# A change to a kernel

A Trainium2 kernel in Tile. Each change is traced through the code before it is run; then its result is given, and at the end why.

## The inputs

From the reference program:

~~~python
D_MODEL = 1024
BATCH = 1
SEQ = 2048
DEPTH = 2
N_A_LAYERS = DEPTH // 2
N_B_LAYERS = DEPTH - N_A_LAYERS
SSM_EXPAND = 2
D_INNER = SSM_EXPAND * D_MODEL
SSM_HEAD_DIM = 64
SSM_HEADS = D_INNER // SSM_HEAD_DIM
SSM_GROUPS = 4
SSM_STATE = 128
CONV_WIDTH = 4
CHUNK = 256
CONV_DIM = D_INNER + 2 * SSM_GROUPS * SSM_STATE
SSM_IN_DIM = D_INNER + CONV_DIM + SSM_HEADS
MLA_HEADS = 16
QK_NOPE = 64
QK_ROPE = 32
V_HEAD = 64
Q_LORA = 384
KV_LORA = 256
ROPE_BASE = 10000.0
Q_BLOCK = 128
MLA_IN_DIM = Q_LORA + MLA_HEADS * V_HEAD
EPS = 1e-6
kernel_name = "yoco_mamba2_mla_hybrid"
~~~

The reference program's inputs, by name, type and shape:

~~~text
x: float32 [1, 2048, 1024]
positions: int32 [1, 2048]
g_pre: float32 [2, 1024]
ssm_w_in: float32 [1, 1024, 5152]
ssm_conv_w: float32 [1, 4, 3072]
ssm_conv_b: float32 [1, 3072]
ssm_dt_bias: float32 [1, 32]
ssm_A_log: float32 [1, 32]
ssm_D: float32 [1, 32]
ssm_g_out: float32 [1, 2048]
ssm_w_out: float32 [1, 2048, 1024]
kv_g_in: float32 [1024]
kv_w_down: float32 [1024, 288]
kv_g_latent: float32 [256]
kv_w_up: float32 [256, 2048]
mla_w_in: float32 [1, 1024, 1408]
mla_g_q: float32 [1, 384]
mla_w_uq: float32 [1, 384, 1536]
mla_w_out: float32 [1, 1024, 1024]
g_final: float32 [1024]
~~~

## The kernel

This version passes the check below. Parts that the changes do not touch are left out, as marked.

~~~python
from contextlib import ExitStack
from itertools import zip_longest
import numpy as np
import concourse.bass as bass
import concourse.tile as tile
from concourse import mybir
from concourse._compat import with_exitstack
F32 = mybir.dt.float32
F32R = mybir.dt.float32r
BF16 = mybir.dt.bfloat16
F16 = mybir.dt.float16
I32 = mybir.dt.int32
AF = mybir.ActivationFunctionType
ALU = mybir.AluOpType
AX = mybir.AxisListType
PSUM = bass.MemoryType.PSUM
DRAM = bass.MemoryType.DRAM
P = 128
T = 2048
D = 1024
DI = 2048
G = 4
H = 32
NH = 16
EPS = 1e-6
TB = 512
NB = T // TB
KD = D // P
NEG = -1.0e30
WRAW = 3
# ... lines 31 to 50 stand in the diff
INV = [
    1.0, 0.5623413324356079, 0.3162277638912201, 0.17782793939113617,
    0.10000000149011612, 0.05623413249850273, 0.03162277489900589, 0.017782794311642647,
    0.009999999776482582, 0.005623413249850273, 0.003162277629598975, 0.0017782794311642647,
    0.0010000000474974513, 0.000562341301701963, 0.0003162277571391314, 0.00017782794020604342,
]
PACKED = (("ident", P), ("triu", P), ("mask", P), ("g0", KD), ("go", 16), ("cw", 96), ("cb", 24),
          ("g1", KD), ("gk", KD), ("gkl", 2), ("gqs", 3), ("inv", 1),
          ("dtb", H), ("ea", H), ("Dsk", H))
PACK = sum(n for _, n in PACKED)
C1, C2, C3 = 6.28125, 1.93500518798828125e-3, 3.01991598196e-7
class Net:
    def __init__(self, tc, a):
        self.tc, self.nc, self.a = tc, tc.nc, a
        self.n = 0
        self.raws, self.turn = ["y", "Xd"], False
    def name(self, s):
        self.n += 1
        return f"{s}_{self.n}"
    def t(self, pool, tag, shape, dt=F32, bufs=None):
        return pool.tile(shape, dt, name=self.name(tag), tag=tag, bufs=bufs)
    def mm3(self, out, l_hi, l_lo, r_hi, r_lo, start, stop):
        mm = self.nc.tensor.matmul
        mm(out, l_hi, r_hi, start=start, stop=False)
        mm(out, l_hi, r_lo, start=False, stop=False)
        mm(out, l_lo, r_hi, start=False, stop=stop)
    def sweep(self, nk, banks, weights, product, evacuate):
        ni, w = len(banks), {}
        order = [(k, i) for i in range(ni) for k in (0, 1)]
        order += [(k, i) for k in range(2, nk - 2) for i in range(ni)]
        order += [(k, i) for i in range(ni) for k in (nk - 2, nk - 1)]
        for n, (k, i) in enumerate(order):
            if k not in w:
                w[k] = weights(k)
            product(banks[i], k, i, w[k], k == 0, k == nk - 1)
            if k == nk - 1:
                evacuate(banks[i], i)
            if n % ni == ni - 1:
                yield
    def split(self, hi, lo, src, scale=None):
        nc = self.nc
        if scale is None:
            nc.scalar.activation(hi, src, AF.Copy)
            nc.vector.tensor_tensor(lo, src, hi.bitcast(F32), ALU.subtract)
        else:
            nc.scalar.activation(hi, src, AF.Copy, scale=scale)
            nc.vector.scalar_tensor_tensor(lo, src, scale, hi.bitcast(F32), ALU.mult, ALU.subtract)
    def pair16(self, hi, lo, src, scale=1.0):
        self.nc.scalar.activation(hi, src, AF.Copy, scale=scale)
        self.nc.vector.scalar_tensor_tensor(lo, src, scale, hi, ALU.mult, ALU.subtract)
    def raw(self, late):
        if not late:
            return self.t(self.wp, "wraw", [P, TB], bufs=WRAW)
        self.raws = self.raws[::-1]
        return self.t(self.sp, self.raws[0], [P, TB], bufs=2)
    def wunit(self, src, n, scale=None, late=False):
        with self.tc.high_priority(AHEAD):
            raw = self.raw(late)
            self.nc.sync.dma_start(raw[:, :n], src)
            if late:
                self.turn = not self.turn
                w = [self.t(self.sp, f"st{2 * self.turn + i}", [P, TB], F32R, bufs=1) for i in range(2)]
# ... lines 113 to 119 left out
        ps = self.t(self.pp, "tr", [P, TB], bufs=4)
# ... lines 121 to 131 left out
    def w_in(self, kind, g, k):
# ... lines 133 to 135 left out
        c0 = (2 - kind) * DI + g * 512
        return w[:, c0:c0 + 512]
    def scan(self, g, kinds, place, hold=False):
        nc = self.nc
        ss = self.t(self.sm, "ss", [P, 3, 4], bufs=2)
        for kind in kinds:
            per = 4 if kind == 0 else 2
            for i in range(KD // per):
                x = place(kind)
                n = D // per
                for j in range(per):
# ... lines 147 to 149 left out
                    if hold:
                        self.held[kind, g, per * i + j] = d
                junk = self.t(self.sp, "yt", [P, D], BF16, bufs=2)
                nc.scalar.activation(junk, x, AF.Square, accum_out=ss[:, kind, i:i + 1])
                yield
            if kind == 0:
                nc.vector.tensor_tensor(ss[:, 0, 0:1], ss[:, 0, 0:1], ss[:, 0, 1:2], ALU.add)
            else:
                nc.vector.tensor_reduce(ss[:, kind, 0:1], ss[:, kind, :], AX.X, ALU.add)
        lo, hi = kinds[0], kinds[-1] + 1
        self.powers(ss[:, lo:hi, 0], hi - lo, self.up[:, g, lo:hi], self.down[:, g, lo:hi])
        nc.vector.tensor_scalar(self.down[:, g, lo:hi], self.down[:, g, lo:hi], self.xdown, None, ALU.mult)
        if hi == 3:
            nc.vector.tensor_scalar(self.half[:, g:g + 1], self.down[:, g, 2:3], 0.5, None, ALU.mult)
        yield
    def wpair(self, b, kind, g, k, w):
        if k in w:
            return w.pop(k)
        nc, n = self.nc, 256 if kind == 0 else 512
        with self.tc.high_priority(AHEAD):
            u = self.t(self.wp, "wsp", [P, 2, 2, n], F16, bufs=WSP)
            d = self.wi_d[kind][g, k // 2]
            if b == 0:
                for j in range(2):
                    raw = self.held.pop((kind, g, k + j), None)
                    if raw is None:
# ... lines 176 to 178 left out
                    self.pair16(u[:, j, 0], u[:, j, 1], raw, self.up[:, g, kind:kind + 1])
# ... lines 180 to 184 left out
    def rsqrt(self, pool, ms, n):
        v = self.nc.vector
        x = self.t(pool, "rsx", [P, 4])[:, :n]
        v.tensor_scalar(x, ms, EPS, None, ALU.add)
# ... lines 189 to 191 left out
        v.tensor_scalar(y.bitcast(I32), b, -1, 0x5F3759DF, ALU.mult, ALU.add)
        for _ in range(3):
# ... lines 194 to 198 left out
            v.scalar_tensor_tensor(y2, q, 1.5, y, ALU.add, ALU.mult)
            y = y2
        return y
    def rows_rms(self, tiles, junk, width):
        nc = self.nc
        ms = self.t(self.sm, "ms", [P, 4])
        for i, (x, j) in enumerate(zip(tiles, junk)):
            nc.scalar.activation(j, x, AF.Square, scale=float(width) ** -0.5,
                                 accum_out=ms[:, i:i + 1])
        return self.rsqrt(self.sm, ms[:, :len(tiles)], len(tiles))
    def transposed(self, tiles, k, tag="tr"):
        ps = self.t(self.pp, tag, [P, TB], bufs=4)
        for i, x in enumerate(tiles):
            self.nc.tensor.transpose(ps[:, i * P:(i + 1) * P], x[:, k * P:(k + 1) * P], self.ident)
        return ps
    def constants(self, cp):
        nc, a = self.nc, self.a
# ... lines 216 to 221 stand in the diff
            at += n
    def layer_constants(self, cp):
        nc, a = self.nc, self.a
        nc.sync.dma_start(self.pack, a["c_pack"])
        wdt = self.t(self.wp, "wraw", [P, TB], bufs=WRAW)[:, :KD * H]
        nc.sync.dma_start(wdt.rearrange("p (k c) -> p k c", k=KD),
                          a["ssm_w_in"][:, DI + 3072:].rearrange("(k p) c -> p k c", p=P))
        self.ones_r = cp.tile([P, P], F32R, name="ones")
        self.ones = self.ones_r.bitcast(F32)
        nc.vector.memset(self.ones, 1.0)
        self.halo = cp.tile([P, 24, 3], F32, name="halo")
        nc.vector.memset(self.halo, 0.0)
# ... lines 234 to 239 stand in the diff
        self.xdown = cp.tile([P, 1], F32, name="xdown")
        self.dtdown = cp.tile([P, 1], F32, name="dtdown")
        ss = self.t(self.sm, "ss", [P, 3, 4], bufs=2)[:, 0, :2]
        junk = self.t(self.sp, "yt", [P, D], BF16, bufs=2)
        nc.scalar.activation(junk[:, :KD], self.g0, AF.Square, accum_out=ss[:, 0:1])
        nc.scalar.activation(junk[:, :KD * H], wdt, AF.Square, accum_out=ss[:, 1:2])
        up, down = (self.t(self.sm, n, [P, 2], bufs=1) for n in ("up0", "down0"))
        self.powers(ss, 2, up, down)
        nc.vector.tensor_scalar(self.xdown, down[:, 0:1], 32.0, None, ALU.mult)
        nc.vector.tensor_scalar(self.dtdown, down[:, 1:2], self.xdown, None, ALU.mult)
        nc.vector.tensor_scalar(self.g0, self.g0, up[:, 0:1], 1.0 / 32, ALU.mult, ALU.mult)
        self.pair16(self.wdt[:, :, 0], self.wdt[:, :, 1], wdt.rearrange("p (k c) -> p k c", k=KD), up[:, 1:2])
        nc.vector.tensor_scalar(self.cw, self.cw, 0.5, None, ALU.mult)
        nc.vector.tensor_scalar(self.cb, self.cb, 0.5, None, ALU.mult)
        nc.vector.tensor_scalar(self.gqs, self.gqs, 96.0 ** -0.5, None, ALU.mult)
# ... lines 255 to 260 stand in the diff
            early = ExitStack()
            self.hh = early.enter_context(tc.tile_pool(name="hh", bufs=8, side="right"))
            self.wp = ctx.enter_context(tc.tile_pool(name="wp", bufs=4))
            self.sp = ctx.enter_context(tc.tile_pool(name="sp", bufs=2))
            cp = ctx.enter_context(tc.tile_pool(name="fc", bufs=1))
            self.fd = ctx.enter_context(tc.tile_pool(name="fd", bufs=2, space=DRAM))
            self.mamba(cp)
            self.mla(early)
    def mamba(self, cp):
        nc = self.nc
        self.state = [None] * G
        self.xn, self.xT, self.dtv, self.conv, self.sz, self.yT, self.rr, self.hs = {}, {}, {}, {}, {}, {}, {}, {}
        items = [(b, g) for b in range(NB) for g in range(G)]
        self.load_x(0, self.a["x"][0:TB])
        self.layer_constants(cp)
        self.held = {}
        first = [self.t(self.sp, "big", [P, D], bufs=2) for _ in range(2)]
        first += [self.t(self.hh, "hs", [P, D], bufs=4) for _ in range(4)]
        first += [self.t(self.sp, "yT", [P, D], bufs=4) for _ in range(4)]
        def later(kind):
            return self.t(self.hh, "hx", [P, D], bufs=4)
        def together(*parts):
            for group in zip_longest(*parts):
                yield
        hold = self.scan(0, (0,), lambda kind: first.pop(0), True)
        rest = self.scan(0, (1, 2), lambda kind: first.pop(0), True)
        ahead = self.scan(1, (0, 1, 2), later)
        for part in (hold, self.prep(0, self.g0), rest, self.steps(0), together(self.xbc(0, 0), ahead),
                     together(self.zgate(0, 0), ahead)):
            for _ in part:
                pass
        for n, (b, g) in enumerate(items):
            parts, total = [], 0
            if n:
                parts.append(self.outp(*items[n - 1]))
                total += 8
            if n + 1 < len(items):
                parts += [self.xbc(*items[n + 1]), self.zgate(*items[n + 1])]
                total += 24
            else:
                parts.append(self.mla_gate(0, 0))
                total += 8
            if b == 0 and g < 2:
                parts.append(self.scan(g + 2, (0, 1, 2), later))
                total += 11
            if g == G - 2 and b + 1 < NB:
                self.load_x(b + 1, self.a["x"][(b + 1) * TB:(b + 2) * TB])
                parts += [self.prep(b + 1, self.g0), self.steps(b + 1)]
                total += 3
            elif g == G - 2:
                self.load_x(NB, self.h_d[0:TB])
                parts += [self.prep(NB), self.value_scale()]
                total += 6
            scan, done, step = self.ssd(b, g), 0, 0
            for part in parts:
                for _ in part:
                    step += 1
                    while done * total < 20 * step and done < 20:
                        next(scan, None)
                        done += 1
            for _ in scan:
                pass
        self.tail = self.outp(*items[-1])
    def value_scale(self):
        nc, v = self.nc, self.nc.vector
        for n in range(2):
            cs = slice(1024 + n * 512, 1536 + n * 512)
            raw = [self.t(self.wp, "wraw", [P, TB], bufs=WRAW) for _ in range(2)]
# ... lines 329 to 331 left out
                nc.scalar.activation(u[:, k], raw[k], AF.Abs, scale=self.gkl[:, k:k + 1])
            yield
            ps = self.t(self.pp, "tr", [P, TB], bufs=4)
            for k in range(2):
                nc.tensor.matmul(ps, self.ones_r, u[:, k], start=k == 0, stop=k == 1)
            x = self.t(self.sp, "cacc", [P, TB], bufs=2)
            v.tensor_scalar(x, ps, TINY, None, ALU.max)
            e = self.t(self.sp, "craw", [P, TB], I32, bufs=3)
            v.tensor_scalar(e, x.bitcast(I32), 23, None, ALU.logical_shift_right)
# ... lines 341 to 347 stand in the diff
                nc.gpsimd.tensor_tensor(raw[k], raw[k], f.bitcast(F32), ALU.mult)
                nc.sync.dma_start(self.wv_d[k * P:(k + 1) * P, n * 512:(n + 1) * 512], raw[k])
            yield
    def load_x(self, b, src, tag="hx"):
        nc = self.nc
        self.xn[b] = xs = [self.t(self.hh, tag, [P, D], bufs=4) for _ in range(4)]
        for i in range(4):
            nc.sync.dma_start(xs[i], src[i * P:(i + 1) * P, :])
        r = self.rows_rms(xs, [self.t(self.sp, "yt", [P, D], BF16, bufs=2) for _ in xs], D)
        parts = 4 if b == 0 else 1
        for c in range(parts):
            for i, x in enumerate(xs):
                v = x[:, c * D // parts:(c + 1) * D // parts]
                if parts > 1 and i == 3:
                    nc.scalar.activation(v, v, AF.Copy, scale=r[:, i:i + 1])
                else:
                    nc.vector.tensor_scalar(v, v, r[:, i:i + 1], None, ALU.mult)
    def prep(self, b, gain=None, tag="tr", each=4):
        xs = self.xn.pop(b)
        self.xT[b] = []
        for k in range(KD):
            ps = self.transposed(xs, k, tag)
            if gain is None:
                u = self.t(self.xq, "xT", [P, 2, TB], F32R, bufs=8)
                self.split(u[:, 0, :], u[:, 1, :], ps)
            else:
                u = self.t(self.xq, "xT", [P, 2, TB], F16, bufs=8)
                self.pair16(u[:, 0, :], u[:, 1, :], ps, gain[:, k:k + 1])
            self.xT[b].append(u)
            if k % each == each - 1:
                yield
    def xbc(self, b, g):
        nc, xT = self.nc, self.xT[b]
        outs = []
        for kind, chans, tag, bufs in ((0, [16 + g, 20 + g], "BC", 4), (1, [4 * g + j for j in range(4)], "xs", 8)):
            banks, made = [self.t(self.pp, "mm", [P, TB], bufs=4) for _ in chans], {}
            def weights(k):
                return self.wpair(b, kind, g, k, made)
            def product(bank, k, i, w, start, stop):
                s = slice(i * P, (i + 1) * P)
                self.mm3(bank, w[0][:, s], w[1][:, s], xT[k][:, 0, :], xT[k][:, 1, :], start, stop)
            def evacuate(bank, i):
# ... lines 390 to 392 left out
                nc.scalar.activation(raw[:, 3:], bank, AF.Copy, scale=self.down[:, g, kind:kind + 1])
                nc.gpsimd.tensor_copy(self.halo[:, ch, :], raw[:, TB:TB + 3])
                acc = self.t(self.sp, "cacc", [P, TB], bufs=2)
                wk = [self.cw[:, 4 * ch + k:4 * ch + k + 1] for k in range(4)]
                nc.scalar.activation(acc, raw[:, 0:TB], AF.Identity, scale=wk[0], bias=self.cb[:, ch:ch + 1])
                for k in range(1, 4):
                    nc.vector.scalar_tensor_tensor(acc, raw[:, k:k + TB], wk[k], acc, ALU.mult, ALU.add)
                o = self.t(self.sp, tag, [P, TB], bufs=bufs)
                nc.scalar.activation(o, acc, AF.Tanh)
                nc.vector.scalar_tensor_tensor(o, o, 1.0, acc, ALU.add, ALU.mult)
                outs.append(o)
            yield from self.sweep(KD, banks, weights, product, evacuate)
        self.conv[b, g] = outs
    def zgate(self, b, g):
        nc, xT = self.nc, self.xT[b]
        banks, out, made = [self.t(self.pp, "mm", [P, TB], bufs=4) for _ in range(4)], [], {}
        def weights(k):
            return self.wpair(b, 2, g, k, made)
        def product(bank, k, i, w, start, stop):
            s = slice(i * P, (i + 1) * P)
# ... lines 413 to 420 left out
    def outp(self, b, g):
# ... lines 422 to 427 left out
        for n in range(2):
            banks = [self.t(self.pp, "mm", [P, TB], bufs=4) for _ in range(4)]
# ... lines 430 to 450 left out
    def steps(self, b):
        nc, v, xT = self.nc, self.nc.vector, self.xT[b]
        ps = self.t(self.pp, "tr", [P, TB], bufs=4)
# ... lines 454 to 460 left out
        ps = self.t(self.pp, "tr", [P, TB], bufs=4)
# ... lines 462 to 464 left out
        both = ps[:, 0:8 * H].rearrange("p (c n h) -> p c n h", c=4, n=2)
# ... lines 466 to 475 left out
        nc.scalar.activation(e, e, AF.Exp, scale=-1.0)
# ... lines 477 to 488 left out
        ps = self.t(self.pp, "tr", [P, TB], bufs=4)
# ... lines 490 to 494 left out
        nc.scalar.activation(ecum, cum, AF.Exp, scale=-1.0)
        nc.scalar.activation(dec, ps[:, P:2 * P], AF.Exp, scale=-1.0)
        v.tensor_tensor(wend, ps[:, P:2 * P], cum, ALU.subtract)
        nc.scalar.activation(wend, wend, AF.Exp, scale=-1.0)
# ... lines 499 to 504 left out
    def ssd(self, b, g):
# ... lines 506 to 521 left out
        for c in range(4):
            s = slice(c * P, (c + 1) * P)
            h0 = c * H + g * 8
            def heads(x):
                return x[:, h0:h0 + 8].unsqueeze(2).to_broadcast([P, 8, 64])
            first = b == 0 and c == 0
            last = b == NB - 1 and c == 3
# ... lines 529 to 571 left out
            if not last:
                pst = self.t(self.pp, "tr", [P, TB], bufs=4)
                self.mm3(pst, Bt[:, 0], Bt[:, 1], Xp[:, 0], Xp[:, 1], True, True)
                if first:
                    st = self.state[g] = self.t(self.sp, f"st{g}", [P, TB], bufs=1)
                    v.tensor_copy(st, pst)
                else:
                    st = self.state[g]
# ... lines 580 to 603 left out
        bufs = {"big": 2, "yT": 4}.get(tag, 1)
        return self.t(self.sp, tag, [P, 2, TB], dt, bufs=bufs)
    def mla(self, early):
# ... lines 607 to 610 left out
        for b in range(NB):
            last = b == NB - 1
# ... lines 613 to 616 left out
            kv = self.mla_kv_down(b, tables)
# ... lines 618 to 677 left out
    def token_gemm(self, xT, w, width, tag):
        banks = [self.t(self.pp, tag, [P, TB], bufs=4) for _ in range(4)]
# ... lines 680 to 704 left out
    def mla_kv_down(self, b, tables):
        nc, a = self.nc, self.a
        banks = self.token_gemm(
# ... lines 708 to 720 left out
    def mla_cq(self, b):
        w_in = self.a["mla_w_in"]
        banks = self.token_gemm(
            self.xT[NB + b],
            lambda k: self.wunit(w_in[k * P:(k + 1) * P, 0:384], 384, self.g1[:, k:k + 1]), 384, "tr")
        nrm, _ = self.latent(banks, 384, 384)
# ... lines 727 to 731 left out
    def mla_gate(self, b, n):
        nc, v, xT, t0, c0 = self.nc, self.nc.vector, self.xT[NB + b], b * TB, 384 + n * 512
        banks = [self.t(self.pp, "mm" if n == 0 else "tr", [P, TB], bufs=4) for _ in range(4)]
        def weights(k):
            return self.wunit(self.a["mla_w_in"][k * P:(k + 1) * P, c0:c0 + 512], 512, self.g1[:, k:k + 1], b + n > 0)
        def product(bank, k, i, w, start, stop):
            s = slice(i * P, (i + 1) * P)
            self.mm3(bank, w[0][:, s], w[1][:, s], xT[k][:, 0, :], xT[k][:, 1, :], start, stop)
        def evacuate(bank, i):
            sz = self.t(self.sp, "xs", [P, TB], bufs=8)
            nc.scalar.activation(sz, bank, AF.Tanh, scale=0.5)
            v.scalar_tensor_tensor(sz, sz, 1.0, bank, ALU.add, ALU.mult)
            r0 = n * 512 + i * P
            (nc.sync if b == NB - 1 else nc.gpsimd).dma_start(self.gate_d[r0:r0 + P, t0:t0 + TB], sz)
        yield from self.sweep(KD, banks, weights, product, evacuate)
    def mla_up(self, b, tables):
        nc, a, cT, t0 = self.nc, self.a, self.cT, b * TB
        def bank(tag):
            return self.t(self.pp, tag, [P, TB], bufs=4)
        def chan(xT, u, i, tag):
            ps, s = bank(tag), slice(i * P, (i + 1) * P)
            for k, x in enumerate(xT):
                self.mm3(ps, u[k][0][:, s], u[k][1][:, s], x[0], x[1], k == 0, k == len(xT) - 1)
# ... lines 755 to 759 left out
        def groups():
            for n in UPS:
                if n < 4:
                    w, c = (a["kv_w_up"], n * 512) if n < 2 else (self.wv_d, (n - 2) * 512)
                    yield n, [self.wunit(w[k * P:(k + 1) * P, c:c + 512], 512) for k in range(2)]
                else:
                    c = (n - 4) * 512
                    yield n, [self.wunit(a["mla_w_uq"][k * P:(k + 1) * P, c:c + 512], 512) for k in range(3)]
        todo = groups()
        ahead = next(todo)
        while ahead:
            (n, w), ahead = ahead, next(todo, None)
            qT = self.qT
            for i in range(2 if n == 6 else 4):
                r0 = n % 2 * 512 + i * P
                if n < 2:
                    out(chan(cT, w, i, "tr"), self.kn_d[r0:r0 + P])
                elif n < 4:
                    ps, s = bank("tr"), slice(i * P, (i + 1) * P)
                    for k in range(2):
                        self.mm3(ps, cT[k][0][:, s], cT[k][1][:, s], *w[k], k == 0, k == 1)
                    u = self.ev(F16).rearrange("p a b -> p (a b)")
                    uv = u.rearrange("p (h s d) -> p h s d", h=8, s=2)
                    self.pair16(uv[:, :, 0, :], uv[:, :, 1, :], ps.rearrange("p (h d) -> p h d", h=8))
                    c0 = (n - 2) * 1024
                    nc.gpsimd.dma_start(self.v_d[t0 + i * P:t0 + (i + 1) * P, c0:c0 + 1024], u)
                elif n < 6:
                    out(chan(qT, w, i, "mm"), self.qn_d[r0:r0 + P])
                else:
                    self.rope(chan(qT, w, i, "mm"), chan(qT, w, i + 2, "mm"), *tables, self.q1_d[i * P:(i + 1) * P],
                              self.q2_d[i * P:(i + 1) * P], P, t0)
                yield
    def open_heads(self):
        self.tail = ExitStack()
# ... lines 794 to 821 stand in the diff
        self.wraw.append(raw)
    def attention(self):
        with ExitStack() as ctx:
# ... lines 825 to 951 stand in the diff
            sp = ctx.enter_context(self.tc.tile_pool(name="bsp", bufs=2, reuse_waits="tile"))
            self.sp = sp
            us = self.t(self.sm, "us", [P, KD])
            nc.sync.dma_start(us, self.us_d.rearrange("(k p) -> p k", p=P))
            W = []
            def weights(k):
                if 2 <= k < 6:
                    W.append(self.t(self.wo, "W", [P, 2, 2, TB], F32R, bufs=4))
                elif k % 2 == 0:
                    pair = self.t(hp, "K", [P, 2, 2, 2, TB], F32R, bufs=2)
                    W.extend((pair[:, 0], pair[:, 1]))
                hi, lo = W[k][:, :, 0], W[k][:, :, 1]
                nc.scalar.activation(hi, self.wraw[k], AF.Copy)
                nc.gpsimd.tensor_tensor(lo, self.wraw[k], hi.bitcast(F32), ALU.subtract)
                if k + 4 < KD:
                    self.load_wo(k + 4)
            def gated(b, k):
                early = b == 0 and k < 2
                ts, rows = slice(b * TB, (b + 1) * TB), slice(k * P, (k + 1) * P)
                if early:
                    s = self.t(self.xq, "xT", [P, 2, TB], bufs=8)
                    o, gt, rb = s[:, 0], s[:, 1], self.t(self.xq, "xT", [P, TB], bufs=8)
# ... lines 974 to 976 left out
                nc.sync.dma_start(o, self.o_d[rows, ts])
                nc.sync.dma_start(gt, self.gate_d[rows, ts])
                for j in range(2):
                    nc.sync.dma_start(rb[j * 64:(j + 1) * 64], self.ri_d[2 * k + j, ts].partition_broadcast(64))
                v.tensor_tensor(gt, gt, rb, ALU.mult)
                v.scalar_tensor_tensor(o, o, us[:, k:k + 1], gt, ALU.mult, ALU.mult)
                u = self.t(self.xq, "xT", [P, 2, TB], F32R, bufs=8) if early else \
# ... lines 984 to 986 left out
            def bank(n):
                return self.t(self.pp, ("mm", "tr")[n], [P, TB], bufs=4)
            def products(ps, u, k, i, n):
                s = slice(i * P, (i + 1) * P)
                self.mm3(ps, u[:, 0, s], u[:, 1, s], W[k][:, n, 0], W[k][:, n, 1], k == 0, k == KD - 1)
            def residual(h, ps, n):
                hv = h[:, n * 512:(n + 1) * 512]
                v.tensor_tensor(hv, hv, ps, ALU.add)
            def final(b, tiles, at):
                r = self.rows_rms(tiles, [self.t(sp, "junk", [P, D], BF16, bufs=2) for _ in tiles], D)
                for i, h in enumerate(tiles):
                    r0 = b * TB + (at + i) * P
                    v.scalar_tensor_tensor(h, h, r[:, i:i + 1], gf, ALU.mult, ALU.mult)
                    nc.sync.dma_start(a["out"][r0:r0 + P, :], h)
            def rows(b):
                hs = [self.t(sp, "h", [P, D], bufs=5) for _ in range(4)]
# ... lines 1003 to 1006 left out
            banks = {(n, i): bank(n) for n in range(2) for i in range(4)}
            for k in range(KD):
                weights(k)
                u = gated(0, k)
                for n in range(2):
                    for i in range(4):
                        products(banks[n, i], u, k, i, n)
# ... lines 1014 to 1017 left out
            for b in range(1, NB):
                oT = []
                for n in range(2):
                    for i in range(4):
                        residual(hs[i], banks[n, i], n)
# ... lines 1023 to 1028 left out
                if b < NB - 1:
                    for n in range(2):
                        for i in range(4):
                            banks[n, i] = bank(n)
                        for k in range(KD):
                            for i in range(4):
                                products(banks[n, i], oT[k], k, i, n)
            for i, h in enumerate(hs):
                ms = self.t(sp, "ms", [P, 2], bufs=2)
                for n in range(2):
# ... lines 1039 to 1042 left out
                    nc.scalar.activation(self.t(sp, "junk", [P, D], BF16, bufs=2)[:, :512], hv, AF.Square,
                                         scale=float(D) ** -0.5, accum_out=ms[:, n:n + 1])
                    if n == 0:
                        v.tensor_tensor(hv, hv, gf[:, :512], ALU.mult)
                v.tensor_tensor(ms[:, 0:1], ms[:, 0:1], ms[:, 1:2], ALU.add)
                r = self.rsqrt(self.sm, ms[:, 0:1], 1)
                lo, hi, r0 = h[:, :512], h[:, 512:], (NB - 1) * TB + i * P
                nc.scalar.activation(lo, lo, AF.Copy, scale=r)
                nc.sync.dma_start(a["out"][r0:r0 + P, :512], lo)
                v.scalar_tensor_tensor(hi, hi, r, gf[:, 512:], ALU.mult, ALU.mult)
                nc.sync.dma_start(a["out"][r0:r0 + P, 512:], hi)
    def run(self):
        tc = self.tc
# ... lines 1056 to 1062 stand in the diff
            self.gate_d = dp.tile([D, T], F32, name="gate_d")
            self.o_d = dp.tile([D, T], F32, name="o_d")
            self.ri_d = dp.tile([NH, T], F32, name="ri_d")
            self.qn_d = dp.tile([1024, 2, T], F32, name="qn_d")
# ... lines 1067 to 1082 stand in the diff
           mla_w_uq, mla_w_out, g_final):
    def cols(v):
        return np.asarray(v).reshape(-1, P).T
    i = np.arange(P)
    up = np.asarray(kv_w_up).reshape(256, NH, 2, 64)
    uq = np.asarray(mla_w_uq)[0].reshape(384, NH, 96)
    pack = {
        "ident": np.eye(P, dtype=np.float32),
        "triu": (i[:, None] <= i[None, :]).astype(np.float32),
        "mask": np.where(i[:, None] >= i[None, :], 0.0, NEG).astype(np.float32),
        "inv": np.tile(np.array(INV, np.float32), P // 16)[:, None],
        "g0": cols(g_pre[0]), "g1": cols(g_pre[1]), "go": cols(ssm_g_out[0]),
        "cw": np.asarray(ssm_conv_w)[0].reshape(4, 24, P).transpose(2, 1, 0).reshape(P, 96),
        "cb": cols(ssm_conv_b[0]), "gk": cols(kv_g_in), "gkl": cols(kv_g_latent), "gqs": cols(mla_g_q[0]),
# ... lines 1097 to 1099 left out
    out = {
        "x": np.asarray(x)[0], "positions": np.asarray(positions)[0],
        "c_pack": np.concatenate([pack[k] for k, _ in PACKED], axis=1),
# ... lines 1103 to 1111 left out
def kernel(**inputs):
    import concourse.bacc as bacc
    from concourse.bass_utils import run_bass_kernel_spmd
# ... lines 1115 to 1119 left out
    aps["out"] = nc.dram_tensor("out_0_dram", (T, D), F32, kind="ExternalOutput").ap()
# ... lines 1121 to 1123 left out
    return r.results[0]["out_0_dram"].reshape(1, T, D)
~~~

## The check

Each version is built for the chip and then run in the instruction-level simulator with its race detector on. The run must end, and the outputs must be finite and agree with the reference within bounds. A version can fail by a data race, a semaphore race, a deadlock, NaN or inf, wrong values, a read of memory that it has not written, or a refusal by the build. The simulator fills memory that was never written with NaN and refuses most reads of bytes that still belong to an earlier tile. Tile gives a tile its slot at its first write; tiles of one tag take their slots in the order in which the code first writes them, while other ready work may be reordered; a deadlock over slots is found when the kernel is built.

## Change 1, to the kernel above

~~~diff
--- before.py
+++ after.py
@@ -31,20 +31,14 @@
 WSP = 6
 AHEAD = 10
 UPS = (0, 1, 2, 3, 6, 4, 5)
-NP = 24
 SZ = 4
 EV0 = ['big', 'Xp', 'big', 'Sp', 'wsp']
 EV1 = ['big', 'yT', 'Xp', 'big', 'Sp']
-LAG = 20
+LEAD = 22.0
+LATE = 5
 DEPTH = 2
-CREDIT = (
-    (("VT",), ("TV",), ("VT",), ("TV",)),
-    (("", "VTVT"), ("", "TTVV"), ("", "TTVV"), ("", "TTVV")),
-    (("TT", "", "VVTV"), ("TV", "", "VTTV"), ("TV", "", "TTVV"), ("TTV", "", "TVV")),
-    (("T", "", "", "VVTTVTV"), ("T", "V", "", "VTTVTV"), ("T", "V", "V", "TVTTV"), ("TV", "V", "", "TVTVT")),
-)
+LIFT = 4.1588830833596715
 MAGIC = 12582912.0
-PSCALE = 32768.0
 TINY = 2.0 ** -100
 TWO_PI = 6.283185307179586
 PI_LO = 3.1415925
@@ -216,6 +210,8 @@
         self.pack = cp.tile([P, PACK], F32, name="pack")
         self.idb = cp.tile([P, P], BF16, name="idb")
         self.mk = cp.tile([P, 2 * P], BF16, name="mk")
+        self.mkT = cp.tile([P, 2 * P], BF16, name="mkT")
+        self.two = cp.tile([P, 1], F32, name="two")
         at = 0
         for name, n in PACKED:
             setattr(self, name, self.pack[:, at:at + n])
@@ -234,6 +230,8 @@
         self.halfpi = cp.tile([P, 1], F32, name="halfpi")
         nc.vector.memset(self.halfpi, TWO_PI / 4)
         nc.vector.memset(self.mk[:, P:], NEG)
+        nc.vector.memset(self.mkT[:, :P], NEG)
+        nc.vector.memset(self.two, 2.0)
         self.wdt = cp.tile([P, KD, 2, H], F16, name="wdt")
         self.up, self.down = (cp.tile([P, G, 3], F32, name=n) for n in ("up", "down"))
         self.half = cp.tile([P, G], F32, name="half")
@@ -255,6 +253,11 @@
         nc.scalar.activation(self.ea, self.ea, AF.Exp)
         nc.vector.tensor_copy(self.idb, self.ident)
         nc.vector.tensor_copy(self.mk[:, 0:P], self.mask)
+        nc.vector.tensor_scalar(self.mkT[:, P:], self.triu, 1.0, -NEG, ALU.subtract, ALU.mult)
+        nc.sync.dma_start(self.kr_d[32, 0].rearrange("(p c) -> p c", c=P), self.ones[0:T // P, :])
+        zero = self.t(self.sp, "yt", [T // P, P], bufs=2)
+        nc.vector.memset(zero, 0.0)
+        nc.sync.dma_start(self.kr_d[32, 1].rearrange("(p c) -> p c", c=P), zero)
     def layers(self):
         with ExitStack() as ctx:
             tc = self.tc
@@ -341,7 +344,7 @@
             f = self.t(self.sp, "cacc", [P, TB], I32, bufs=2)
             v.tensor_scalar(f, e, -1, 264, ALU.mult, ALU.add)
             v.tensor_scalar(f, f, 23, None, ALU.logical_shift_left)
-            v.tensor_scalar(e, e, -25, None, ALU.add)
+            v.tensor_scalar(e, e, -10, None, ALU.add)
             v.tensor_scalar(e, e, 23, None, ALU.logical_shift_left)
             nc.sync.dma_start(self.us_d[n * 512:(n + 1) * 512], e[0:1, :].bitcast(F32))
             for k in range(2):
@@ -794,28 +797,31 @@
         self.hp = self.tail.enter_context(
             self.tc.tile_pool(name="hp", bufs=2, side="right", reuse_waits="tile"))
         self.keys, self.vals, self.quer = {}, {}, {}
-        self.load_k(0, 0, NB - 1)
+        self.load_k(0, 0, NB - 1, self.nc.gpsimd)
     def load_vq(self):
-        self.load_k(0, NB - 1, NB)
-        self.load_q(0, 0)
-        self.load_v(0)
-        for n in range(1, NB):
-            self.load_q(0, n)
-    def load_k(self, h, lo, hi):
-        nc, ts = self.nc, slice(lo * TB, hi * TB)
+        queue = self.nc.gpsimd
+        self.load_k(0, NB - 1, NB, queue)
+        self.load_q(0, 0, queue)
+        self.load_v(0, queue)
+        self.load_q(0, 1, queue)
+    def load_k(self, h, lo, hi, queue):
+        ts = slice(lo * TB, hi * TB)
         if lo == 0:
-            self.keys[h] = self.t(self.hp, "K", [96, 2, T], F32R, bufs=2)
-        nc.gpsimd.dma_start(self.keys[h][0:64, :, ts], self.kn_d[h * 64:(h + 1) * 64, :, ts])
-        nc.gpsimd.dma_start(self.keys[h][64:96, :, ts], self.kr_d[:, :, ts])
-    def load_v(self, h):
-        V = self.vals[h] = self.t(self.xq, "xT", [P, T // P, P], F16, bufs=8)
-        self.nc.gpsimd.dma_start(V, self.v_d[:, h * P:(h + 1) * P].rearrange("(k p) d -> p k d", p=P))
-    def load_q(self, h, n):
-        nc, ts = self.nc, slice(n * TB, (n + 1) * TB)
-        Q = self.quer[h, n] = self.t(self.xq, "xT", [96, 2, TB], F32R, bufs=8)
-        nc.gpsimd.dma_start(Q[0:64], self.qn_d[h * 64:(h + 1) * 64, :, ts])
-        nc.gpsimd.dma_start(Q[64:80], self.q1_d[h * 16:(h + 1) * 16, :, ts])
-        nc.gpsimd.dma_start(Q[80:96], self.q2_d[h * 16:(h + 1) * 16, :, ts])
+            self.keys[h] = self.t(self.hp, "K", [97, 2, T], F32R, bufs=2)
+        K = self.keys[h].bitcast(F32)
+        queue.dma_start(K[0:64, :, ts], self.kn_d[h * 64:(h + 1) * 64, :, ts])
+        queue.dma_start(K[64:97, :, ts], self.kr_d[:, :, ts])
+    def load_v(self, h, queue, pool=None):
+        V = self.t(pool, "V", [P, T // P, P], F16, bufs=2) if pool else self.t(self.xq, "xT", [P, T // P, P], F16, bufs=8)
+        self.vals[h] = V
+        queue.dma_start(V, self.v_d[:, h * P:(h + 1) * P].rearrange("(k p) d -> p k d", p=P))
+    def load_q(self, h, n, queue=None):
+        queue, ts = queue or self.nc.sync, slice(n * TB, (n + 1) * TB)
+        Q = self.quer[h, n] = self.t(self.xq, "xT", [97, 2, TB], F32R, bufs=8)
+        Q = Q.bitcast(F32)
+        queue.dma_start(Q[0:64], self.qn_d[h * 64:(h + 1) * 64, :, ts])
+        queue.dma_start(Q[64:80], self.q1_d[h * 16:(h + 1) * 16, :, ts])
+        queue.dma_start(Q[80:96], self.q2_d[h * 16:(h + 1) * 16, :, ts])
     def load_wo(self, k):
         raw = self.t(self.wo, "wr", [P, 2, TB], bufs=4)
         self.nc.sync.dma_start(raw.rearrange("p n c -> p (n c)"), self.a["mla_w_out"][k * P:(k + 1) * P, :])
@@ -825,127 +831,155 @@
             self.wo = self.tail.enter_context(self.tc.tile_pool(name="wo", bufs=1, side="right", reuse_waits="tile"))
             self.wraw = []
             sp = ctx.enter_context(self.tc.tile_pool(name="asp", bufs=2, reuse_waits="tile"))
+            ap = ctx.enter_context(self.tc.tile_pool(name="ap", bufs=2, space=PSUM, reuse_waits="tile"))
             with self.tc.manual_schedule(engines={mybir.EngineType.PE}):
-                self.heads(sp)
-    def heads(self, sp):
-        nc, v = self.nc, self.nc.vector
-        begun = []
+                self.heads(ap, sp)
+    def heads(self, ap, sp):
+        nc, v, gp = self.nc, self.nc.vector, self.nc.gpsimd
+        mm, act = nc.tensor.matmul, nc.scalar.activation
         keys, vals, quer = self.keys, self.vals, self.quer
-        def cuts(kv):
-            out, at = [], 0
-            while at < kv:
-                w = min(TB, kv - at)
-                if kv - at == TB + P:
-                    w = 384
-                out.append((at, max(w, 256)))
-                at += w
-            return out
-        def scores(h, qb, st):
-            if h + 1 < NH:
-                if qb == 2:
-                    self.load_k(h + 1, 0, NB)
-                    self.load_v(h + 1)
-                self.load_q(h + 1, qb)
-            Q, K = quer.pop((h, qb)), keys[h]
-            late = []
+        jobs = [(h, qb) for h in range(NH) for qb in range(NB)]
+        size = [4 * qb + 2.5 for qb in range(NB)]
+        recip = {}
+        def chunks(qb, j):
+            kv = qb * TB + (j + 1) * P
+            n = 1 if kv <= TB else 2 if kv <= 2 * TB else 4
+            return n, max(kv // n, 256)
+        def tops(h, qb):
+            steps = sum(max(chunks(qb, j)[0] // 2, 1) for j in range(4))
+            Q, K = quer[h, qb], keys[h]
+            mx = self.t(sp, "mx", [P, 2, 4], bufs=3)
+            if qb in (1, 2):
+                self.load_q(h, qb + 1)
+            elif qb == 3 and h + 1 < NH:
+                self.load_q(h + 1, 0)
+            done = 0
             for j in range(4):
                 qs = slice(j * P, (j + 1) * P)
-                parts = cuts(qb * TB + (j + 1) * P)
-                nb = len(parts)
-                mx = self.t(sp, "mx", [P, 4], bufs=4)
-                banks = []
-                for n, (c0, w) in enumerate(parts):
-                    if late:
-                        late.pop(0)()
-                    begun.append(0)
-                    s = self.t(self.pp, "tr" if len(begun) <= 18 and len(begun) % 2 == 1 else "mm", [P, TB], bufs=4)
-                    ks = slice(c0, c0 + w)
-                    self.mm3(s[:, :w], Q[:, 0, qs], Q[:, 1, qs], K[:, 0, ks], K[:, 1, ks], True, n < nb - 1)
-                    if n == nb - 1:
-                        if qb == j == 0:
-                            nc.tensor.matmul(s[:, 0:w], self.idb, self.mk, start=False, stop=True)
-                        else:
-                            nc.tensor.matmul(s[:, w - P:w], self.idb, self.mk[:, 0:P], start=False, stop=True)
-                    v.tensor_reduce(mx[:, n:n + 1], s[:, :w], AX.X, ALU.max)
-                    banks.append((s, w))
-                    yield CREDIT[qb][j][n]
-                nm = self.t(sp, "nm", [P, 1], bufs=4)
-                v.tensor_reduce(nm, mx[:, :nb], AX.X, ALU.max, negate=True)
-                p = {}
-                sm = self.t(sp, "sm", [P, 4], bufs=4)
-                st["P"].append(p)
-                def exp(n, j=j, nb=nb, parts=parts, banks=banks, nm=nm, p=p, sm=sm):
-                    s, w = banks[n]
-                    x = self.t(sp, "Pr", [P, TB], bufs=NP)
-                    nc.scalar.activation(x[:, :w], s[:, :w], AF.Exp, bias=nm, accum_out=sm[:, n:n + 1])
-                    for c in range(0, w, P):
-                        p[(parts[n][0] + c) // P] = x[:, c:c + P]
-                    if n == nb - 1:
-                        v.tensor_reduce(sums[h][:, 4 * qb + j:4 * qb + j + 1], sm[:, :nb], AX.X, ALU.add)
-                late += [lambda n=n, f=exp: f(n) for n in range(nb)]
-            for f in late:
-                f()
-        def turn(h, qb, kb, st):
-            jj = max(kb - 4 * qb, 0)
-            pt = self.t(self.pp, "tr", [P, TB], bufs=4)
-            for j in range(jj, 4):
-                nc.tensor.transpose(pt[:, j * P:(j + 1) * P], st["P"][j][kb], self.ident)
-            c = slice(jj * P, TB)
-            u = self.t(sp, "PTs", [P, 2, TB], F16, bufs=5)
-            self.pair16(u[:, 0, c], u[:, 1, c], pt[:, c], PSCALE)
-            return u[:, :, c], c
-        def values(h, qb, kb, st, u, c):
-            if kb == 0:
-                st["O"] = self.t(self.pp, "tr", [P, TB], bufs=4)
-            nk = 4 * qb + 4
-            nc.tensor.matmul(st["O"][:, c], vals[h][:, kb, :], u[:, 0], start=kb == 0, stop=False)
-            nc.tensor.matmul(st["O"][:, c], vals[h][:, kb, :], u[:, 1], start=False, stop=kb == nk - 1)
-            if kb == nk - 1:
-                finish(h, qb, st)
-        def finish(h, qb, st):
-            o = self.t(sp, "Os", [P, TB], bufs=3)
-            nc.scalar.activation(o, st["O"], AF.Copy)
-            od = self.o_d[h * 64:(h + 1) * 64, qb * TB:(qb + 1) * TB]
-            store = nc.sync.dma_start(od, o[0:64, :])
-            if h == NH - 3:
-                with self.tc.issue_after(store.ins):
-                    self.load_wo(qb)
-            nc.gpsimd.dma_start(od, o[64:128, :], accum_op=ALU.add)
+                n, w = chunks(qb, j)
+                both = min(n, 2)
+                for m in range(max(n // 2, 1)):
+                    s = self.t(ap, "M", [P, 2, TB], bufs=1)
+                    for i in range(both):
+                        c0, last = (2 * m + i) * w, 2 * m + i == n - 1
+                        mm(s[:, i, :w], Q[0:96, 0, qs], K[0:96, 0, c0:c0 + w], start=True, stop=not last)
+                        if last and qb == j == 0:
+                            mm(s[:, i, :w], self.idb, self.mk, start=False, stop=True)
+                        elif last:
+                            mm(s[:, i, w - P:w], self.idb, self.mk[:, 0:P], start=False, stop=True)
+                    if both == 2:
+                        v.tensor_reduce(mx[:, m, j:j + 1], s[:, :, :w], AX.XY, ALU.max)
+                    else:
+                        v.tensor_reduce(mx[:, m, j:j + 1], s[:, 0, :w], AX.X, ALU.max)
+                    done += 1
+                    if qb == 3 and done == 5 and h + 1 < NH:
+                        self.load_q(h + 1, 1)
+                    if done == steps:
+                        if n == 4:
+                            v.tensor_tensor(mx[:, 0], mx[:, 0], mx[:, 1], ALU.max)
+                        nm, hl = self.t(sp, "nm", [P, 4], bufs=3), self.t(sp, "hl", [P, 2, 4], F32R, bufs=3)
+                        gp.tensor_scalar(nm, mx[:, 0], -1.0, LIFT, ALU.mult, ALU.add)
+                        gp.tensor_copy(hl[:, 0], nm)
+                        gp.tensor_tensor(hl[:, 1], nm, hl[:, 0].bitcast(F32), ALU.subtract)
+                        d = self.nm_d[h, qb]
+                        nc.sync.dma_start(d.rearrange("a j p -> p a j"), hl.bitcast(F32))
+                        nc.sync.dma_start(Q[96:97].bitcast(F32), d.rearrange("a j p -> (a j p)").rearrange("(o a t) -> o a t", o=1, a=2))
+                    yield size[qb] / steps
+        def probs(h, qb, m, st):
+            Q, K = quer[h, qb], keys[h]
+            s = self.t(ap, "S", [P, 2, TB], bufs=2)
+            x = self.t(sp, "x" if m else "x0", [P, 2, TB], bufs=4)
+            u = self.t(sp, "PTs", [P, 2, 2, TB], F16, bufs=5)
+            cols = []
+            for i in range(2):
+                kb = 2 * m + i
+                jj = kb - 4 * qb
+                c0 = max(jj, 0) * P
+                w0 = min(c0, 2 * P)
+                ks = slice(kb * P, (kb + 1) * P)
+                self.mm3(s[:, i, w0:], K[:, 0, ks], K[:, 1, ks], Q[:, 0, w0:], Q[:, 1, w0:], True, jj < 0)
+                if jj == 3:
+                    mm(s[:, i, w0:], self.idb, self.mkT, start=False, stop=True)
+                elif jj >= 0:
+                    mm(s[:, i, c0:c0 + P], self.idb, self.mkT[:, P:], start=False, stop=True)
+                cols.append(slice(c0, TB))
+            if m == 2 * qb:
+                parts = [(slice(i, i + 1), cols[i]) for i in range(2)]
+            else:
+                parts = [(slice(0, 2), slice(2 * P, TB) if m > 2 * qb else slice(0, TB))]
+            for i, c in parts:
+                act(x[:, i, c], s[:, i, c], AF.Exp)
+                act(u[:, 0, i, c], s[:, i, c], AF.Exp)
+                v.tensor_tensor(u[:, 1, i, c], x[:, i, c], u[:, 0, i, c], ALU.subtract)
+            if m == 0:
+                st["sum"] = x[:, 0]
+            for i in range(0 if m else 1, 2):
+                c = cols[i]
+                gp.tensor_tensor(st["sum"][:, c], st["sum"][:, c], x[:, i, c], ALU.add)
+            if m == 2 * qb + 1:
+                quer.pop((h, qb))
+            return u, cols
+        def values(h, qb, m, st, u, cols):
+            if m == 0:
+                st["O"] = self.t(ap, "O", [P, TB], bufs=2)
+            last = 2 * qb + 1
+            for i, c in enumerate(cols):
+                V = vals[h][:, 2 * m + i, :]
+                mm(st["O"][:, c], V, u[:, 0, i, c], start=m + i == 0, stop=False)
+                mm(st["O"][:, c], V, u[:, 1, i, c], start=False, stop=m == last and i == 1)
+            if m == last:
+                o = self.t(sp, "Os", [P, TB], bufs=3)
+                act(o, st["O"], AF.Copy)
+                od = self.o_d[h * 64:(h + 1) * 64, qb * TB:(qb + 1) * TB]
+                store = nc.sync.dma_start(od, o[0:64, :])
+                if h == NH - 3:
+                    with self.tc.issue_after(store.ins):
+                        self.load_wo(qb)
+                gp.dma_start(od, o[64:128, :], accum_op=ALU.add)
+                late.append([LATE, h, qb, st["sum"]])
+        def total(h, qb, acc):
+            ps = self.t(ap, "M", [P, 2, TB], bufs=1)
+            for j in range(4):
+                mm(ps[:, 0, j:j + 1], acc[:, j * P:(j + 1) * P], self.two, start=True, stop=True)
+            if qb == 0:
+                recip[h] = self.t(sp, "ri", [P, 16], bufs=2)
+            v.reciprocal(recip[h][:, 4 * qb:4 * qb + 4], ps[:, 0, 0:4])
             if qb == NB - 1:
-                ri = self.t(sp, "ri", [P, 16], bufs=2)
-                v.reciprocal(ri, sums[h])
-                v.tensor_scalar(ri, ri, 0.5, None, ALU.mult)
-                ps = self.t(self.pp, "tr", [P, TB], bufs=4)
-                nc.tensor.transpose(ps[:16, 0:P], ri, self.ident)
+                ps = self.t(ap, "M", [P, 2, TB], bufs=1)
+                nc.tensor.transpose(ps[:16, 0, 0:P], recip[h], self.ident)
                 r = self.t(sp, "rT", [16, P], bufs=2)
-                nc.scalar.activation(r, ps[:16, 0:P], AF.Copy)
+                act(r, ps[:16, 0, 0:P], AF.Copy)
                 nc.sync.dma_start(self.ri_d[h].rearrange("(j q) -> j q", q=P), r)
-        jobs = [(h, qb) for h in range(NH) for qb in range(NB)]
-        states = [{"P": []} for _ in jobs]
-        sums = {}
         def ahead():
-            for n, (h, qb) in enumerate(jobs):
-                if qb == 0:
-                    sums[h] = self.t(sp, "sum", [P, 16], bufs=3)
-                yield from scores(h, qb, states[n])
-        units = [(h, qb, kb, states[n]) for n, (h, qb) in enumerate(jobs) for kb in range(4 * qb + 4)]
-        held = []
-        def work(what):
-            if what == "T" and units:
-                a = units.pop(0)
-                held.append((a, turn(*a)))
-            elif what == "V" and held and (len(held) > DEPTH or not units):
-                a, (u, c) = held.pop(0)
-                values(*a, u, c)
-        step = 0
-        for credit in ahead():
-            step += 1
-            if step > LAG:
-                for what in credit:
-                    work(what)
-        while units or held:
-            work("T")
-            work("V")
+            for h, qb in jobs:
+                yield from tops(h, qb)
+        lead, at, there = ahead(), 0.0, 0.0
+        held, late = [], []
+        def settle(end=False):
+            if held and (end or len(held) > DEPTH):
+                values(*held.pop(0))
+            for x in late:
+                x[0] -= 1
+            if late and (end or late[0][0] <= 0):
+                total(*late.pop(0)[1:])
+        for h, qb in jobs:
+            if h + 1 < NH and qb == 1:
+                self.load_k(h + 1, 0, NB, nc.sync)
+            if h + 1 < NH and qb == 2:
+                self.load_v(h + 1, nc.sync, sp)
+            st = {}
+            for m in range(2 * qb + 2):
+                while there < at + LEAD:
+                    step = next(lead, None)
+                    if step is None:
+                        break
+                    there += step
+                u, cols = probs(h, qb, m, st)
+                at += size[qb] / (2 * qb + 2)
+                held.append((h, qb, m, st, u, cols))
+                settle()
+        while held or late:
+            settle(True)
     def back(self):
         nc, a, v, hp = self.nc, self.a, self.nc.vector, self.hp
         with ExitStack() as ctx:
@@ -1056,7 +1090,6 @@
         with ExitStack() as whole:
             cp = whole.enter_context(tc.tile_pool(name="const", bufs=1))
             dp = whole.enter_context(tc.tile_pool(name="dram", bufs=1, space=DRAM))
-            self.pp = whole.enter_context(tc.tile_pool(name="pp", bufs=4, space=PSUM))
             self.sm = whole.enter_context(tc.tile_pool(name="sm", bufs=4))
             self.constants(cp)
             self.h_d = dp.tile([T, D], F32, name="h_d")
@@ -1067,16 +1100,19 @@
             self.q1_d = dp.tile([256, 2, T], F32, name="q1_d")
             self.q2_d = dp.tile([256, 2, T], F32, name="q2_d")
             self.kn_d = dp.tile([1024, 2, T], F32, name="kn_d")
-            self.kr_d = dp.tile([32, 2, T], F32, name="kr_d")
+            self.kr_d = dp.tile([33, 2, T], F32, name="kr_d")
+            self.nm_d = dp.tile([NH, NB, 2, 4, P], F32, name="nm_d")
             self.v_d = dp.tile([T, 2048], F16, name="v_d")
             self.wv_d = dp.tile([256, 1024], F32, name="wv_d")
             self.us_d = dp.tile([1024], F32, name="us_d")
             self.wi_d = [dp.tile([G, KD // 2, P, 2, 2, n], F16, name=f"wi{i}_d") for i, n in enumerate((256, 512, 512))]
             self.wo_d = dp.tile([G, 2, 4, P, 2, TB], F32, name="wo_d")
             self.xq = whole.enter_context(tc.tile_pool(name="xq", bufs=8, side="right"))
-            self.layers()
+            with tc.tile_pool(name="pp", bufs=4, space=PSUM) as self.pp:
+                self.layers()
             self.attention()
-            self.back()
+            with tc.tile_pool(name="pq", bufs=4, space=PSUM, reuse_waits="tile") as self.pp:
+                self.back()
             self.tail.close()
 def layout(x, positions, g_pre, ssm_w_in, ssm_conv_w, ssm_conv_b, ssm_dt_bias, ssm_A_log, ssm_D,
            ssm_g_out, ssm_w_out, kv_g_in, kv_w_down, kv_g_latent, kv_w_up, mla_w_in, mla_g_q,
~~~

### Trace

1. Hunks in order.
- Constants: drops `NP`, `LAG`, `CREDIT`, `PSCALE`. Adds `LEAD`, `LATE`, `LIFT` (ln 64).
- `constants`: adds `mkT` [P,256] BF16 and `two` [P,1].
- `layer_constants`: memsets both, fills `mkT[:, P:]`, and writes `kr_d[32, 0]` from `ones` and `kr_d[32, 1]` through a small `"yt"` tile.
- `value_scale`: exponent offset goes from -25 to -10.
- Loads: K and Q get 97 partitions, DMAs go through `bitcast(F32)`, V goes to tag `"V"` after head 0, and queues become arguments.
- `heads`: rewritten as `tops`, `probs`, `values`, `total`, with PSUM tags M, S, O.
- `run`: `pp` covers only `layers`, `ap` covers attention, `pq` covers `back`. `kr_d` has 33 rows and `nm_d` is new.

2. PSUM space. M is [P,2,512] F32, two banks, bufs=1. S is two banks times 2. O is one bank times 2. That gives 2+4+2 = 8. `pp` closes after `self.layers()` and `pq` opens after `attention`, and `back` takes "mm" and "tr" at four banks each from it. Eight banks in each phase, never two pools at once.

3. Row 96 of K: who writes it? `self.ones[0:T // P, :]` is [16,128] into `kr_d[32, 0]`, and zero [16,128] goes into `kr_d[32, 1]`. `kr_d` is made before `layers()`, and `ones` and `sp` exist by then. `K[64:97, :, ts]` takes 33 rows from `kr_d[:, :, ts]`. The rope write of rows 0 to 31 is in left-out lines, so its slicing cannot be read.

4. Row 96 of Q. `hl` [P,2,4] goes to `nm_d[h, qb]` as "a j p -> p a j". It is read back flat as [1,2,512], so t = 128j+p, which is the query index in Q. `mm3` yields 1·hi + 1·lo + 0·hi, the shift. Could a rounding difference in the GpSimd copy to F32R hurt? Any error is one constant per query, and it enters both O and the sum, so it cancels. The store and the load pass through one DRAM tile. DMAs on one queue are not ordered by the queue when the later one reads what the earlier one wrote, but Tile tracks the dependence and places the wait.

5. DMA dtype. A float32r destination casts and must be issued from GpSimd, per the Trainium skill's DMA page. The sync loads use `K = self.keys[h].bitcast(F32)` and `Q = Q.bitcast(F32)` from F32 DRAM, so nothing casts. `Q[96:97].bitcast(F32)` and `hl.bitcast(F32)` match too. V is F16 to F16.

6. `tops` by hand.
- qb=0 j=0: kv=128, n=1, w=256, mask `mk` over 256 columns, second half NEG.
- qb=1 j=0: kv=640, n=2, w=320. The last 128 columns of chunk 1 are keys 512..639, the diagonal.
- qb=3 j=3: n=4, w=512.
- Each chunk starts in its own bank. `mx[:, 1]` is written for every j when n=4, and only then read. The reduce over XY reads only the written `:w` of both banks.
- GpSimd touches only SBUF `mx`, `nm`, `hl`.

7. `probs` by hand, output [keys, queries].
- `mkT[:, P:]` is (triu-1)·1e30: zero for key ≤ query, else -1e30, as required.
- qb=0 m=0: kb=0 writes 0:512 and masks 0:128. kb=1 writes 128:512 and masks 128:256. The exps run separately over exactly those ranges.
- m=1: kb=2 and kb=3 both write 256:512. kb=3 masks both halves. One exp covers 256:512 for both, all of it written.
- qb=3 m=0: full 512 columns, `jj < 0` closes the group with stop.
- The sum starts as `x[:, 0]`, all 512 columns. Later adds use `cols`. The first add overwrites `x[:, 0]` after the subtract has read it; the WAR is tracked.

8. Scale. The peak is about 64, well inside fp16. O = 64Σpv, and `two` makes the reciprocal 1/(2·64·Σp). Before, the product was 2^15·0.5·Σpv/Σp. The lost 2^15 is returned by -25 → -10. For small weights the fp16 low part keeps absolute error near 3e-8 against a sum of roughly 64 or more. Is the max from hi products alone enough? It only shifts; overflow needs an error near 7 in the exponent.

9. `values` and `total`. The first matmul covers 0:512 with start, and the rest accumulate on subranges. `total` runs four start=True matmuls into separate columns of one bank. Start clears bits, not data, and none of them accumulates further, so all four columns survive (the Trainium skill, PSUM page). Reciprocal column 4qb+j, transposed, lands in `ri_d[h]` at (j q). Fine.

10. Slot deadlock over PE's fixed order. Steps per job are 2, 4, 6, 8. If a job ends at step t, its last values is issued at t+2. `late` counts 5,4,...,0, so total is issued at t+6. `x0` has four slots, and the job four later starts at least 12 steps after t. PTs: five slots, two held. M is allocated in code order, one user at a time. O has two.

11. Q slots in tag "xT". `there` leads `at` by 22 plus a step; job sizes are 2.5, 6.5, 10.5, 14.5. Near the end of (0,3), at=32.2 and there≥54.2, so tops is inside (1,3). Live: Q03, Q10, Q11, Q12, Q13, Q20 and V0, seven of eight. If slots turn as a ring, Q20 takes V0's slot. V0's last read is issued two steps later, and PE needs nothing from Q20 before that. At the start of (h,3), 22 > 14.5, so row 96 is already queued.
Loads: qb 1 and 2 load the next, qb 3 loads (h+1,0), and at `done == 5` of 8 loads (h+1,1). (0,0) and (0,1) come from `load_vq`.

12. K and V slots. K[h+1] is loaded at job (h,1), at=34h+2.5; tops (h+1,0) begins when at is about 34h+12. Its slot held K[h-1], last read in probs (h-1,3), already issued. V[h+1] is loaded at (h,2) into one of two slots; V[h-1] ended about step 2 of head h.

13. SBUF. asp: x 16K, x0 16K, PTs 20K, V 8K, Os 6K, and small tiles, about 68K. Before it was Pr 48K, PTs 10K, Os 6K. With xq 32K, K 32K and wo about 48K, the total stays well under 208K. The layers phase grows by roughly 0.6K, and its total cannot be formed here. The `"yt"` zero tile fits its slot.

14. Weighing. No certain fault appears. The riskiest new access is `Q[96:97]`, written by a DRAM round trip while PE reads `Q[0:96]`. The partitions are disjoint, and the full read in `probs` comes after the 22-unit lead, ordered by Tile. Remaining doubts are unseen lines (rope's `kr_d` slice, the layers space) and slot waits. The forecast is a pass.

Verdict before the run: it passes the check (chance of passing: 75 in 100).

### Result

The version passed the check. It also gave the right result on a Trainium2 chip.

## Why change 1 passed

A near version deadlocked:

~~~text
DeadlockException: Deadlock detected!
Tile V_4270_22908 (needed by I-22909, InstDMACopy from kernel.py::817) is waiting for a slot of tag 'V' of pool 'asp' (bufs=2); all of that tag's slots are held by V_4036_21714, V_4153_22311.
Tile x0_4132_22199 (needed by I-22207, InstActivation from kernel.py::911) is waiting for a slot of tag 'x0' of pool 'asp' (bufs=2); all of that tag's slots are held by x0_4080_21922, x0_4123_22146.
Tile S_4142_22251 (needed by I-22254, InstMatmult from kernel.py::68) is waiting for a slot of tag 'S' of pool 'ap' (bufs=2); all of that tag's slots are held by S_4131_22198, S_4136_22221.
[cut]
~~~

From that version to this one:

~~~diff
--- before.py
+++ after.py
@@ -345,5 +345,5 @@
             v.tensor_scalar(f, e, -1, 264, ALU.mult, ALU.add)
             v.tensor_scalar(f, f, 23, None, ALU.logical_shift_left)
-            v.tensor_scalar(e, e, -25, None, ALU.add)
+            v.tensor_scalar(e, e, -10, None, ALU.add)
             v.tensor_scalar(e, e, 23, None, ALU.logical_shift_left)
             nc.sync.dma_start(self.us_d[n * 512:(n + 1) * 512], e[0:1, :].bitcast(F32))
@@ -889,5 +889,5 @@
             Q, K = quer[h, qb], keys[h]
             s = self.t(ap, "S", [P, 2, TB], bufs=2)
-            x = self.t(sp, "x" if m else "x0", [P, 2, TB], bufs=4 if m else 2)
+            x = self.t(sp, "x" if m else "x0", [P, 2, TB], bufs=4)
             u = self.t(sp, "PTs", [P, 2, 2, TB], F16, bufs=5)
             cols = []
~~~

The riskiest place is the life of `x0`. `st["sum"] = x[:, 0]` keeps it until `total` reads it, and `manual_schedule` fixes PE's order.

If a job's last step is t, `held` delays its last `values` to t+2, and `LATE = 5` puts `total` at the end of step t+6. After (h,3), (h+1,0) takes t+1 and t+2, and (h+1,1) needs a third `x0` at t+3, while the first two wait for totals at t+6 and t+8.

With two slots the exp at t+3 cannot start, so its `S` is never released. `S` has two slots: t+3 and t+4 fill them, and the scores of t+5 block PE before the total of t+6 that would free an `x0`.

The message shows this ring: `x0_4132` waits on `x0_4080` and `x0_4123`; `S_4142` waits on `S_4131` and `S_4136`. Matching them to t+3, t+4 and t+5 is likely, as is `V_4270` being a consequence.

`bufs=4` removes it. At most three `x0` are live, and the tile four jobs on comes at t+13 or later. The deciding rule, a slot wait closed into a ring by fixed PE order, comes from the code and the message.

The trace in hindsight. Step 10 decided it: it puts total at t+6, after the job's end, and sets four slots against a job "at least 12 steps after t". The recount gives t+13 at the earliest. It did not say that two slots would fail, nor follow the coupling through `S`, but its reason for the pass holds.



The pass settles the `kr_d` slice of rope, left open in step 3 as left out, and the space of the layers phase in step 13, which could not be formed. It shows that the `"xT"` slots of step 11 cause no deadlock, but not that they turn as a ring.

To carry over. When a tile stays live until a deliberately delayed instruction on an engine with fixed order, count how many later tiles of its tag are first written before that instruction, and whether the PSUM slots in between let the engine reach it.
